# A change to a kernel

A Trainium2 kernel in raw Bass. Each change is traced through the code before it is run; then its result is given, and at the end why.

## The inputs

From the reference program:

~~~python
D_MODEL = 1024
BATCH = 1
SEQ = 256
DEPTH = 1
SSD_INNER = D_MODEL
SSD_HEAD_DIM = 64
SSD_HEADS = SSD_INNER // SSD_HEAD_DIM
SSD_GROUPS = 4
SSD_STATE = 128
SSD_CHUNK = 128
SSD_CONV = 4
SSD_BC = SSD_GROUPS * SSD_STATE
SSD_CONV_CH = SSD_INNER + 2 * SSD_BC
DT_MIN = 0.001
DT_MAX = 0.1
ATT_HEAD_DIM = 64
ATT_HEADS = D_MODEL // 128
ATT_INNER = ATT_HEADS * ATT_HEAD_DIM
Q_BLOCK = 128
N_GROUPS = 4
EXPERTS_PER_GROUP = 4
N_EXPERTS = N_GROUPS * EXPERTS_PER_GROUP
TOP_K = 2
EXPERT_FF = D_MODEL // 2
IN_SIZES = (SSD_INNER, SSD_CONV_CH, SSD_HEADS, ATT_INNER, ATT_INNER, ATT_INNER, ATT_HEADS, D_MODEL, D_MODEL)
N_IN = sum(IN_SIZES)
N_MOD = 6
DEEPNORM_ALPHA = (2 * DEPTH) ** 0.25
DEEPNORM_BETA = (8 * DEPTH) ** -0.25
LN_EPS = 1e-5
DEPTH_2 = 2
HEAD_DIM = 64
ROPE_THETA = 10000.0
NORM_EPS = 1e-6
QUERY_BLOCK = 128
N_MEM = 256
SWA_HEADS = 8
SWA_KV_HEADS = 2
SWA_WINDOW = 128
NSA_HEADS = 8
NSA_KV_GROUPS = 2
NSA_CMP_BLOCK = 32
NSA_CMP_STRIDE = 16
NSA_SEL_BLOCK = 64
def setup_inputs(seed=0):
    out = dict(first_inputs(seed))
    for name, value in second_inputs(seed + 1).items():
        if name != "x":
            out[name + "_2"] = value
    return out
def setup_inputs(seed=0):
    import zlib
    import numpy as np
    out = dict(_drawn_inputs(seed))
    spreads = {}
    factors = {'b_mod': 3.553,
     'conv_b': 5.441,
     'd_skip': 3.688,
     'ssd_norm_w': 4.55,
     'b_router_group': 6.046,
     'b_router_expert': 8.0,
     'swa_sinks_2': 3.651,
     'nsa_pe_k_2': 8.0,
     'mla_q_norm_2': 3.851,
     'norm_xattn_2': 3.464}
    for name, (base, spread) in spreads.items():
        noise = np.random.default_rng([zlib.crc32(name.encode()), seed]).standard_normal(out[name].shape)
        drawn = base * np.exp(spread * noise) if base else spread * noise
        out[name] = jnp.asarray(drawn.astype(out[name].dtype))
    for name, factor in factors.items():
        out[name] = (out[name] * factor).astype(out[name].dtype)
    return out
~~~

## The kernel

This version passes the check below. Parts that the changes do not touch are left out, as marked.

~~~python
from contextlib import ExitStack
import numpy as np
import concourse.bass as bass
from concourse import mybir
F32 = mybir.dt.float32
F32R = mybir.dt.float32r
I32 = mybir.dt.int32
ALU = mybir.AluOpType
ACT = mybir.ActivationFunctionType
AX_X = mybir.AxisListType.X
P = 128
SEQ = 256
TB = SEQ // P
D = 1024
KD = D // P
HALF = 512
# ... lines 17 to 19 left out
SSD_HEADS, SSD_P, SSD_GROUPS, SSD_N = 16, 64, 4, 128
SSD_R = SSD_HEADS // SSD_GROUPS
CONV_TILES = (D + 2 * SSD_GROUPS * SSD_N) // P
CONV_K = 4
FOX_HEADS = 8
# ... lines 25 to 35 left out
LAYERS = 2
HEADS, HD = 8, 64
# ... lines 38 to 40 left out
MLA_Q, MLA_KV, MLA_QK, MLA_ROPE = 384, 256, 96, 32
XH, XD = 4, 128
# ... lines 43 to 49 left out
SLOTS = 3
SLOT = KD * HALF
# ... lines 52 to 54 left out
    def __init__(self, ap, full, free, given=0):
        self.ap, self.full, self.free, self.given = ap, full, free, given
        self.start, self.per, self.uses, self.total = {}, {}, {}, given
    def begin(self, part, per_round):
        self.part, self.start[part], self.per[part], self.uses[part] = part, self.total, per_round, []
    def turn(self, name, rnd=0):
# ... lines 61 to 68 left out
    def nth(self, part, name, rnd=0):
        return self.start[part] + rnd * self.per[part] + self.uses[part].index(name) + 1
class Steps:
    def __init__(self, eng, sem):
        self.eng, self.sem, self.base, self.n, self.rnd, self.per = eng, sem, 0, 0, 0, 0
    def begin(self, rnd, per):
        self.n, self.rnd, self.per = 0, rnd, per
    def done(self, ins):
        ins.then_inc(self.sem, 1)
        self.n += 1
    def settle(self):
        self.eng.wait_ge(self.sem, self.base + self.rnd * self.per + self.n)
# ... lines 81 to 83 left out
        self.n, self.rnd, self.per = 0, 0, 0
class Named:
    def __init__(self, sem, **parts):
        self.sem, self.parts, self.start, total = sem, {}, {}, 0
        for part, (rounds, names) in parts.items():
            self.parts[part], self.start[part] = names, total
            total += rounds * len(names)
        self.total = total
    def at(self, part, name, rnd=0):
        names = self.parts[part]
        return self.start[part] + rnd * len(names) + names.index(name) + 1
# ... lines 95 to 102 stand in the diff
                + ["bra", "brb", "brc", "memk", "out0", "out1", "memv", "xq", "xo"]
                + [f"gu{i}" for i in range(KFF // 2)] + [f"fd{i}" for i in range(6)])
# ... lines 105 to 107 left out
SEL_STEPS = [("sel", pp, qb) for pp in range(2) for qb in range(TB)]
WIN_STEPS = [("win", pp, qb) for pp in range(2) for qb in range(TB)]
# ... lines 110 to 116 stand in the diff
    if name.startswith("in"):
        return KD * (IN_AT[int(name[2:]) + 1] - IN_AT[int(name[2:])])
    return (KFF % KF) * D if name == "fd5" else SLOT
# ... lines 120 to 132 left out
    place, at, landed = {}, 0, [0] * SLOTS
    for part, (rounds, names) in PARTS.items():
        per = [0] * SLOTS
# ... lines 136 to 145 left out
PLACE = place_chunks()
LAYER_USES = {"G0": 34, "G1": 34, "S": 27, "P": 27, "O": 44, "X": 28}
LAYER_DVE_STEPS = 132
def two_blocks(nc, t, out):
    with ExitStack() as ctx, nc.allow_non_contiguous_dma(reason="small vectors turned onto partitions"):
        def sb(name, shape, dt=F32):
            return ctx.enter_context(nc.sbuf_tensor(name, shape, dt))
        def sem(name):
            return ctx.enter_context(nc.semaphore(name))
# ... lines 155 to 160 stand in the diff
        ident = sb("ident", [P, P])
# ... lines 162 to 170 left out
        angle = sb("angle", [P, 4, TB, HD // 2])
# ... lines 172 to 177 left out
        bias24 = sb("bias24", [P, SSD_HEADS + FOX_HEADS])
        a_log_b = sb("a_log_b", [P, SSD_HEADS])
        d_skip_b = sb("d_skip_b", [P, SSD_HEADS])
        sp = sb("sp", [P, 6, TB, SSD_HEADS + FOX_HEADS])
        dt_a = sb("dt_a", [P, 5, TB, SSD_HEADS])
# ... lines 183 to 208 left out
        cmp_k = sb("cmp_k", [P, 2 * CMP])
# ... lines 210 to 215 stand in the diff
            assert at + n <= ARENA, (at, shape)
# ... lines 217 to 223 left out
        at = 0
# ... lines 225 to 244 left out
        PAD = SEQ + CONV_K - 1
        BIAS_ROW = P - (len(MOD_CHUNKS) - len(MOD_FIRST)) * (HALF // P)
        xbc_pad = view(at, CONV_TILES, PAD)
# ... lines 248 to 260 left out
        q_t, k_t, v_rows = view(at, 4, SEQ), view(at + 1024, 4, SEQ), view(at + 2048, TB, HALF)
# ... lines 262 to 266 left out
        S_AT = at
# ... lines 268 to 273 left out
        at = 0
# ... lines 275 to 310 left out
        at = S_AT + 3072
# ... lines 312 to 318 left out
        def view_r(name, at, *shape):
            return nc.alloc_sbuf_tensor_at(name, [P, *shape], F32R, offset=arena_at + at * 4)
# ... lines 321 to 326 stand in the diff
        o_high = {"a": view_r("oa_high", ROT_AT + 1024, KF, SEQ), "b": view_r("ob_high", KT_AT, KF, SEQ), "c": view_r("oc_high", KT_AT + 1024, KF, SEQ)}
# ... lines 328 to 335 left out
        S, PT = bank("s", 2, 2), bank("p", 4, 2)
        O, X = bank("o", 6, 1), bank("x", 7, 1)
        G, BANKS = (G0, G1), {"G0": G0, "G1": G1, "S": S, "P": PT, "O": O, "X": X}
# ... lines 339 to 353 left out
        in_c, in_vec = sem("in_c"), sem("in_vec")
# ... lines 355 to 357 left out
        sp_exp, sp_ln, sp_abs, sp_one = sem("sp_exp"), sem("sp_ln"), sem("sp_abs"), sem("sp_one")
        conv_done, conv_tanhed = sem("conv_done"), sem("conv_tanhed")
        angle_ready, sines_ready = sem("angle_ready"), sem("sines_ready")
        sums_exp, forget_ready = sem("sums_exp"), sem("forget_ready")
# ... lines 362 to 370 stand in the diff
        expert_landed = [sem(f"expert_landed_{name}") for name in PAIR_CHUNKS]
# ... lines 372 to 381 left out
        rows = Named(sem("rows_ready"), first=(1, ["h_left", "h_right", "gy", "mg", "h2"]),
# ... lines 383 to 393 left out
        def chunk(eng, part, name, rnd=0):
            slot, count, per = PLACE[part, name]
            eng.wait_ge(landed[slot], count + rnd * per)
            return ring[:, slot, :]
        def keys(w, k, n):
            return w[:, 0:k * n].rearrange("p (k n) -> p k n", n=n)
        block = ctx.enter_context(nc.Block())
        @block.tensor
        def _(pe):
# ... lines 403 to 417 left out
            def turn_rows(tag, pieces, rnd=0, size=P, ready={}):
                for r in range(0, len(pieces), 2):
# ... lines 420 to 423 left out
                    for i, piece in enumerate(pieces[r:r + 2]):
                        for tb in range(TB):
# ... lines 426 to 437 stand in the diff
                for tb in blocks:
                    b = banks_of(part, tag)[tb]
                    claim(b, tag, rnd)
                    both = passes(lhs, w)
                    for k in range(nk):
                        for i, (x, a) in enumerate(both):
                            ins = pe.matmul(b.ap[:, 0:n], x[:, k, tb * P:(tb + 1) * P], a[:, k, lo:lo + n],
                                            start=k == 0 and i == 0, stop=k == nk - 1 and i == len(both) - 1)
                    ins.then_inc(b.full, 1)
                if last:
                    used[part, name] = (b, tag)
            def product_turned(part, name, tag, rhs, w, nk, rnd=0):
                for f in range(4):
                    b = G[f // 2]
                    if f % 2 == 0:
                        claim(b, tag, rnd)
                    for k in range(nk):
                        both = passes(w, rhs)
                        for i, (a, x) in enumerate(both):
                            ins = pe.matmul(b.ap[:, (f % 2) * SEQ:(f % 2 + 1) * SEQ], a[:, k, f * P:(f + 1) * P], x[:, k, :],
                                            start=k == 0 and i == 0, stop=k == nk - 1 and i == len(both) - 1)
                    if f % 2:
                        ins.then_inc(b.full, 1)
                used[part, name] = (G1, tag)
# ... lines 462 to 547 left out
            turn_rows("h", [lambda tb, k=k: h_rows[:, tb, k * P:(k + 1) * P] for k in range(KD)],
                      ready={0: (rows.sem, rows.at("first", "h_left")), 2: (rows.sem, rows.at("first", "h_right"))})
# ... lines 550 to 561 stand in the diff
                pe.wait_ge(b.free, b.nth("first", "v"))
            pe.wait_ge(forget_ready, 1)
# ... lines 564 to 591 left out
            for c in range(TB):
                for g in range(SSD_GROUPS):
                    b = G[g % 2]
                    claim(b, f"seg{c}{g}")
                    for r in range(SSD_R):
                        h = g * SSD_R + r
# ... lines 598 to 604 stand in the diff
            for g in range(SSD_GROUPS):
# ... lines 606 to 612 stand in the diff
# ... lines 613 to 620 left out
# ... lines 621 to 639 stand in the diff
# ... lines 640 to 737 left out
                pe.wait_ge(rows.sem, rows.at("layer", "mix", l))
# ... lines 739 to 746 left out
                pe.wait_ge(rows.sem, rows.at("layer", "lat", l))
# ... lines 748 to 758 left out
                pe.wait_ge(rows.sem, rows.at("layer", "twice", l))
                turn_rows("nsc", [pair(kc_twice, 0, i) for i in range(4)], l)
                pe.wait_ge(rows.sem, rows.at("layer", "swa", l))
# ... lines 762 to 765 left out
                pe.wait_ge(rows.sem, rows.at("layer", "nsa", l))
# ... lines 767 to 772 left out
                pe.wait_ge(rows.sem, rows.at("layer", "blk", l))
# ... lines 774 to 780 left out
                pe.wait_ge(rows.sem, rows.at("layer", "hcv", l))
# ... lines 782 to 800 left out
                    pe.wait_ge(probs.sem, probs.at("layer", tag, l))
# ... lines 802 to 811 left out
                pe.wait_ge(rows.sem, rows.at("layer", "mk", l))
# ... lines 813 to 818 left out
                        pe.wait_ge(rows.sem, rows.at("layer", "ob", l))
# ... lines 820 to 824 left out
                        pe.wait_ge(rows.sem, rows.at("layer", "mem", l))
# ... lines 826 to 829 left out
                pe.wait_ge(rows.sem, rows.at("layer", "merged", l))
# ... lines 831 to 835 left out
                pe.wait_ge(rows.sem, rows.at("layer", "xattn", l))
# ... lines 837 to 846 left out
                pe.wait_ge(rows.sem, rows.at("layer", "ffn", l))
# ... lines 848 to 872 left out
        def _(sync):
# ... lines 874 to 906 left out
            def load(part, name, rnd=0):
# ... lines 908 to 927 left out
                for d, s in zip(dsts, pieces):
                    sync.dma_start(d, s).then_inc(landed[slot], 16)
                last[slot] = (part, name, rnd)
            sync.dma_start(c_col[:, :], t["c"].rearrange("a (p k) -> p (a k)", p=P)).then_inc(in_c, 16)
            for name in FIRST_CHUNKS:
# ... lines 933 to 939 stand in the diff
            def load_pair(p, q):
                for j, name in enumerate(PAIR_CHUNKS):
                    where, count = done_with[name]
# ... lines 943 to 1012 left out
        def _(act):
# ... lines 1014 to 1028 left out
            def copy_turned(part, tag, n, dst, rnd=0, size=P):
                for r in range(n):
                    b = (X, O)[r % 2]
                    d = dst(r)
                    act.wait_ge(b.full, b.nth(part, f"{tag}{r}", rnd))
                    act.activation(d, b.ap[0:size, 0:d.shape[1] * SEQ].rearrange("p (k n) -> p k n", n=SEQ), ACT.Copy).then_inc(b.free, 1)
            def take(part, name, dst, func=ACT.Copy, scale=1.0, rnd=0):
                for i, b in enumerate(banks_of(part, name)):
                    d = dst(i)
                    act.wait_ge(b.full, b.nth(part, name, rnd))
                    src = b.ap[:, 0:d.free_size()]
                    if len(d.shape) == 3:
                        src = src.rearrange("p (a n) -> p a n", n=d.shape[2])
                    act.activation(d, src, func, scale=scale).then_inc(b.free, 1)
# ... lines 1043 to 1050 stand in the diff
                n = chunk_size(name)
                act.activation(high_w[name][:, 0:n], ring[:, slot, 0:n], ACT.Copy).then_inc(high_ready.sem, 1)
# ... lines 1053 to 1073 left out
            def attention(part, steps, rnd=0, filler=None, between={}):
                exp_step(part, steps[0], rnd)
                for n, step in enumerate(steps):
# ... lines 1077 to 1082 left out
                    act.activation(probs_t[:, :, 0:kb, :], PT.ap[:, :].rearrange("p (i b n) -> p i b n", i=4, b=2)[:, :, 0:kb, :], ACT.Copy)\
# ... lines 1084 to 1113 stand in the diff
                b, i = G[tb], int(name[2:])
                act.wait_ge(b.full, b.nth("first", name))
                act.activation(gate_ssd[:, tb, i * HALF:(i + 1) * HALF], b.ap[:, :], ACT.Tanh, scale=0.5).then_inc(b.free, 1)
# ... lines 1117 to 1120 left out
            act.activation(dt_a[:, 4], dt_a[:, 4], ACT.Exp).then_inc(sums_exp, 1)
            act.wait_ge(O.full, O.nth("first", "b_rows"))
            act.activation(b_rows[:, :, :], O.ap[:, :].rearrange("p (g n) -> p g n", n=SSD_N), ACT.Copy).then_inc(O.free, 1)
# ... lines 1124 to 1133 stand in the diff
            copy_turned("first", "mg", 4, lambda r: h_t[:, 2 * r:2 * r + 2, :])
# ... lines 1135 to 1171 left out
                def done(tag):
                    b = banks_of("layer", tag)[1]
                    return b.full, b.nth("layer", tag, l)
                make_high("in1", l, (last_used, l + 1))
                act.wait_ge(x_ready.sem, x_ready.start["layer"] + l)
# ... lines 1177 to 1187 left out
                act.wait_ge(var_ready.sem, var_ready.at("layer", "qn", l))
# ... lines 1189 to 1210 left out
                    act.wait_ge(masked.sem, masked.at("layer", tag, l))
# ... lines 1212 to 1266 left out
        def _(dve):
# ... lines 1268 to 1270 left out
            def across(v, n):
                return v.unsqueeze(1).broadcast_to([v.shape[0], n, v.shape[1]])
# ... lines 1273 to 1278 left out
            def turned_low(tag, tiles, dst, high, rnd, gains=None, whole=None):
                for k in range(tiles):
                    b, i = (X, O)[k // 2 % 2], k % 2
                    if i == 0:
                        dve.wait_ge(x_high.sem, x_high.at("layer", f"{tag}{k // 2}", rnd))
# ... lines 1284 to 1288 left out
                    elif i == 1:
                        ins = dve.tensor_tensor(dst[:, k - 1:k + 1, :], b.ap[:, :].rearrange("p (k n) -> p k n", n=SEQ),
# ... lines 1291 to 1296 stand in the diff
                dve.wait_ge(rstd_ready.sem, rstd_ready.at(part, name, rnd))
# ... lines 1298 to 1392 left out
            def add_modulation(i):
                slot, count, _ = PLACE["first", MOD_CHUNKS[i]]
                w, total = keys(ring[:, slot, :], KD, HALF), mod_cols(i)
                dve.wait_ge(landed[slot], count)
                for k in range(KD):
                    if k == 0:
                        ins = dve.tensor_scalar(total, w[:, k, :], c_act[:, k:k + 1], None, ALU.mult)
                    else:
                        ins = dve.scalar_tensor_tensor(total, w[:, k, :], c_act[:, k:k + 1], total, ALU.mult, ALU.add)
                    if k < KD - 1:
                        st.done(ins)
                        st.settle()
                ins.then_inc(mod_parts, 1)
            def take_modulation(i):
                b = mod_bank(i)
                dve.wait_ge(b.full, b.nth("first", MOD_CHUNKS[i]))
                plus = 0.0 if i // 2 in (0, 3) else 1.0
                dve.tensor_scalar(mod_cols(i), b.ap[:, 0:HALF], plus, None, ALU.add).then_inc(b.free, 1)
# ... lines 1411 to 1416 left out
            for half, name in enumerate(("h_left", "h_right")):
# ... lines 1418 to 1422 left out
                scale_shift(h_rows[:, :, cols], mod[:, 1, cols], mod[:, 0, cols]).then_inc(rows.sem, 1)
            dve.wait_ge(X.full, X.nth("first", "conv_col"))
# ... lines 1425 to 1432 stand in the diff
                st.done(dve.tensor_scalar(angle[:, 2, tb, :], inv_freq[:, :], pos_f[:, tb:tb + 1], None, ALU.mult))
# ... lines 1434 to 1452 left out
            dve.wait_ge(sines_ready, 1)
            hh = HD // 2
            st.done(dve.tensor_copy(rope_c[:, :, 0:hh], angle[:, 1]))
# ... lines 1456 to 1499 stand in the diff
                    for tile in range(4 * c, 4 * c + 4):
# ... lines 1501 to 1511 left out
                ins.then_inc(conv_done, 1)
# ... lines 1513 to 1530 stand in the diff
                    dve.wait_ge(b.full, b.nth("first", f"att{half}"))
# ... lines 1532 to 1559 left out
            for i in range(TB * SSD_GROUPS):
# ... lines 1561 to 1566 stand in the diff
            dve.wait_ge(S.full, S.nth("first", "yo"))
            dve.tensor_tensor(xs[:, 0], S.ap[:, :].rearrange("p (h d) -> p h d", d=SSD_P), over(dt_a[:, 3, 1, :], SSD_P), ALU.mult).then_inc(S.free, 1)
# ... lines 1569 to 1573 left out
# ... lines 1574 to 1579 stand in the diff
                    dve.wait_ge(b.full, b.nth("first", f"so{i}"))
                    dve.scalar_tensor_tensor(gate_ssd[:, tb, cols], gate_ssd[:, tb, cols], 1.0, b.ap[:, :], ALU.add, ALU.mult).then_inc(b.free, 1)
# ... lines 1582 to 1588 stand in the diff
# ... lines 1589 to 1603 left out
# ... lines 1604 to 1609 stand in the diff
            for b in G:
# ... lines 1611 to 1720 left out
# ... lines 1721 to 1731 stand in the diff
                    st.done(dve.tensor_scalar(w2_k[:, i, :], w2[:, 0, :], 0.5, None, ALU.mult))
# ... lines 1733 to 1746 stand in the diff
# ... lines 1747 to 1763 left out
# ... lines 1764 to 1771 stand in the diff
                rope([(by_head(nsa_q[:, tb, :]), by_head(proj[:, tb, C_BQ:C_KC]), tb) for tb in range(TB)]
                     + [(by_head(nsa_k[:, tb, 0:P]), by_head(proj[:, tb, C_KS:C_VS]), tb) for tb in range(TB)]
                     + [(by_head(nsa_k[:, tb, P:]), by_head(proj[:, tb, C_KW:C_VW]), tb) for tb in range(TB)], hh, cos64, sin64).then_inc(rows.sem, 1)
# ... lines 1775 to 1779 left out
                rms_rows("layer", "kvn", MLA_KV, RMS_EPS, lambda tb: proj[:, tb, C_KV:C_KR], lambda tb: lat[:, tb, MLA_Q:], l).then_inc(rows.sem, 1)
# ... lines 1781 to 1787 left out
                dve.wait_ge(rows.sem, rows.at("layer", "nsa", l))
# ... lines 1789 to 1860 left out
                def branch(i):
# ... lines 1862 to 1868 stand in the diff
# ... lines 1869 to 1879 left out
# ... lines 1880 to 1907 stand in the diff
                        x = x_rows[:, tb, half * HALF:(half + 1) * HALF]
# ... lines 1909 to 1915 stand in the diff
                    dve.wait_ge(ff_high_ready, l * (KFF // 2) + c + 1)
                    dve.tensor_tensor(ff_low[:, 2 * c:2 * c + 2, :], v, ff_high[:, 2 * c:2 * c + 2, :].bitcast(F32), ALU.subtract).then_inc(ff_low_ready, 1)
                for c in range(KFF // 2):
                    dve.wait_ge(gate_tanhed, l * (KFF // 2) + c + 1)
                    dve.scalar_tensor_tensor(ff_tmp[:, 2 + c % 2, :], ff_tmp[:, c % 2, :], 1.0, G0.ap[:, :], ALU.add, ALU.mult).then_inc(G0.free, 1)
                    dve.wait_ge(G1.full, G1.nth("layer", f"gu{c}", l))
# ... lines 1922 to 1933 stand in the diff
# ... lines 1934 to 1968 left out
~~~

## The check

Each version is built for the chip and then run in the instruction-level simulator with its race detector on. The run must end, and the outputs must be finite and agree with the reference within bounds. A version can fail by a data race, a semaphore race, a deadlock, NaN or inf, wrong values, a read of memory that it has not written, or a refusal by the build. The simulator fills memory that was never written with NaN and refuses most reads of bytes that still belong to an earlier tile.

## Change 1, to the kernel above

~~~diff
--- before.py
+++ after.py
@@ -95,8 +95,8 @@
 MOD_CHUNKS = [f"mod{i}" for i in range(6 * D // HALF)]
 MOD_FIRST = [MOD_CHUNKS[i] for i in (0, 2, 1, 3)]
 MOD_SUMMED = [0, 2, 8, 9, 10, 11]
-FIRST_CHUNKS = (MOD_FIRST + ["dtf"] + [f"xbc{i}" for i in range(4)] + ["q", "k", "v", "mod8", "z0", "mod9", "z1", "mod10", "ga0", "mod11", "ga1",
-                "gs0", "att", "gs1", "mod4", "so0", "so1", "mod5", "o0", "o1", "mod6", "mod7"])
+FIRST_CHUNKS = (MOD_FIRST + ["dtf"] + [f"xbc{i}" for i in range(4)] + ["q", "k", "v", "z0", "z1", "ga0", "ga1", "mod8", "gs0", "mod9", "att", "gs1",
+                "mod4", "so0", "so1", "mod10", "mod5", "o0", "o1", "mod11", "mod6", "mod7"])
 PAIR_CHUNKS = ["gate0", "up0", "gate1", "up1", "down0", "down1"]
 GATE_CHUNKS = [f"g{i}" for i in range(6)]
 LAYER_CHUNKS = ([f"in{i}" for i in IN_ORDER] + ["g0", "qb", "kvb", "g1", "g2", "cmp", "g3", "g4", "g5"]
@@ -110,7 +110,8 @@
 MLA_STEPS = [("mla", pp, qb) for pp in range(2) for qb in range(TB)]
 X_STEPS = [("x", 0, qb) for qb in range(TB)]
 LAYER_STEPS = SWA_STEPS + CMP_STEPS + SEL_STEPS + WIN_STEPS + MLA_STEPS + X_STEPS
-FILLERS = {("fox", 0, 0): ("gs0", 0), ("swa", 0, 0): "g1", ("sel", 0, 0): "g5"}
+FILLERS = {("fox", 0, 0): ("gs0", 0), ("fox", 0, 1): ("gs0", 1), ("swa", 0, 0): "g1", ("sel", 0, 0): "g5"}
+FIRST_SPLIT = [f"xbc{i}" for i in range(4)] + ["q", "k", "v", "z0", "z1", "ga0", "ga1"]
 SPLIT = [f"in{i}" for i in IN_ORDER] + ["bra", "brb", "brc", "memk", "out0", "out1", "memv", "xq", "xo"] + [f"gu{i}" for i in range(KFF // 2)] + [f"fd{i}" for i in range(6)]
 SPLIT_X = [f"{tag}{i}" for tag, n in (("mix", 4), ("oa", 2), ("ob", 2), ("oc", 2), ("mem", 4), ("mg", 4), ("hx", 4), ("ox", 2), ("hf", 4)) for i in range(n)]
 def chunk_size(name):
@@ -155,6 +156,7 @@
         ring_at = -(-nc.sbuf_base // 32) * 32
         ring = sb("ring", [P, SLOTS, SLOT])
         x_rows = sb("x_rows", [P, TB, D])
+        h_rows_at = -(-nc.sbuf_base // 32) * 32
         h_rows = sb("h_rows", [P, TB, D])
         h_t_at = -(-nc.sbuf_base // 32) * 32
         h_t = sb("h_t", [P, KD, SEQ])
@@ -210,6 +212,7 @@
         arena_at = -(-nc.sbuf_base // 32) * 32
         arena = sb("arena", [P, ARENA])
         ring_r = nc.alloc_sbuf_tensor_at("ring_r", [P, SLOTS, SLOT], F32R, offset=ring_at)
+        first_low = nc.alloc_sbuf_tensor_at("first_low", [P, KD, SEQ], F32R, offset=h_rows_at)
         h_t_r = nc.alloc_sbuf_tensor_at("h_t_r", [P, KD, SEQ], F32R, offset=h_t_at)
         def view(at, *shape):
             n = int(np.prod(shape))
@@ -321,6 +324,9 @@
         early_places = view_r("early_w0", QT_AT + SLOT, SLOT), view_r("early_w1", QT_AT, SLOT)
         late_places = view_r("late_w0", 0, SLOT), view_r("late_w1", LAT_AT, SLOT)
         high_w = {name: (early_places if name.startswith("in") else late_places)[i % 2] for i, name in enumerate(SPLIT)}
+        first_places = view_r("first_w0", S_AT - 2048, SLOT), view_r("first_w1", 0, SLOT)
+        high_w.update({name: first_places[i % 2] for i, name in enumerate(FIRST_SPLIT)})
+        first_high = view_r("first_high", 6 * D + CONV_TILES * SEQ, KD, SEQ)
         mix_high, mix_low = view_r("mix_high", LAT_AT, KD, SEQ), view_r("mix_low", LAT_AT + KD * SEQ, KD, SEQ)
         ROT_AT, KT_AT = QT_AT - 2816, QT_AT + 2048
         o_low = {"a": view_r("oa_low", LAT_AT - 1024, KF, SEQ), "b": view_r("ob_low", SLOT, KF, SEQ), "c": view_r("oc_low", ROT_AT, KF, SEQ)}
@@ -362,9 +368,10 @@
         seg_exp, seg_cut, decay_ready = sem("seg_exp"), sem("seg_cut"), sem("decay_ready")
         conv_ready, xdt_ready = sem("conv_ready"), sem("xdt_ready")
         route_in, route_out = sem("route_in"), sem("route_out")
-        high_ready = Named(sem("high_ready"), layer=(LAYERS, SPLIT))
-        low_ready = Named(sem("low_ready"), layer=(LAYERS, SPLIT))
+        high_ready = Named(sem("high_ready"), first=(1, FIRST_SPLIT), layer=(LAYERS, SPLIT))
+        low_ready = Named(sem("low_ready"), first=(1, FIRST_SPLIT), layer=(LAYERS, SPLIT))
         x_high = Named(sem("x_high"), layer=(LAYERS, SPLIT_X))
+        first_low_ready = sem("first_low_ready")
         ff_high_ready, ff_low_ready = sem("ff_high_ready"), sem("ff_low_ready")
         gate_tanhed, ff_used = sem("gate_tanhed"), sem("ff_used")
         picked_ready, rounds_ready, sums_cleared = sem("picked_ready"), sem("rounds_ready"), sem("sums_cleared")
@@ -426,12 +433,12 @@
                             ins = pe.transpose(b.ap[0:size, i * SEQ + tb * P:i * SEQ + (tb + 1) * P], piece(tb), ident[:, :])
                     ins.then_inc(b.full, 1)
             def weights(part, name, k, n, rnd=0):
-                if part == "layer" and name in SPLIT:
-                    return split_chunk(name, k, n, rnd)
+                if name in (SPLIT if part == "layer" else FIRST_SPLIT):
+                    return split_chunk(name, k, n, rnd, part)
                 return keys(chunk(pe, part, name, rnd), k, n)
-            def split_chunk(name, k, n, rnd):
-                pe.wait_ge(low_ready.sem, low_ready.at("layer", name, rnd))
-                return keys(high_w[name], k, n), keys(ring_r[:, PLACE["layer", name][0], :], k, n)
+            def split_chunk(name, k, n, rnd, part="layer"):
+                pe.wait_ge(low_ready.sem, low_ready.at(part, name, rnd))
+                return keys(high_w[name], k, n), keys(ring_r[:, PLACE[part, name][0], :], k, n)
             def passes(lhs, rhs):
                 return [(lhs[0], rhs[0]), (lhs[0], rhs[1]), (lhs[1], rhs[0])] if isinstance(lhs, tuple) else [(lhs, rhs)]
             def product_rows(part, name, tag, lhs, w, nk, lo, n, rnd=0, last=True, blocks=range(TB)):
@@ -550,12 +557,14 @@
             turned("first", "h", 4)
             w = chunk(pe, "first", "dtf")[:, 0:KD * 24].rearrange("p (k n) -> p k n", n=24)
             product_rows("first", "dtf", "dtf", h_t, w, KD, 0, 24)
-            for name in ["xbc0", "xbc1", "xbc2", "xbc3", "q", "k"]:
-                product_turned("first", name, name, h_t, keys(chunk(pe, "first", name), KD, HALF), KD)
-            for name, i in (("v", None), ("z0", 8), ("z1", 9), ("ga0", 10), ("ga1", 11)):
-                product_rows("first", name, name, h_t, keys(chunk(pe, "first", name), KD, HALF), KD, 0, HALF)
-                if i:
-                    modulation(i)
+            pe.wait_ge(first_low_ready, 1)
+            for name in FIRST_SPLIT:
+                w, x = weights("first", name, KD, HALF), (first_high, first_low)
+                if name in ("v", "z0", "z1", "ga0", "ga1"):
+                    product_rows("first", name, name, x, w, KD, 0, HALF)
+                else:
+                    product_turned("first", name, name, x, w, KD)
+            modulation(8)
             def gate_half(name, tb):
                 product_rows("first", name, name, h_t, keys(chunk(pe, "first", name), KD, HALF), KD, 0, HALF, last=tb == 1, blocks=(tb,))
             for b in G:
@@ -598,7 +607,7 @@
                         ins = pe.matmul(b.ap[:, r * P:(r + 1) * P], dt_a[:, 1, c, h:h + 1].broadcast_to([P, P]), tri[:, 0:P],
                                         start=True, stop=True)
                     ins.then_inc(b.full, 1)
-            gate_half("gs0", 1)
+            gate_half("gs1", 0)
             pe.wait_ge(xdt_ready, 1)
             pe.wait_ge(O.free, O.nth("first", "b_rows"))
             claim(S, "states")
@@ -606,7 +615,8 @@
                 ins = pe.matmul(S.ap[:, g * SEQ:(g + 1) * SEQ], b_rows[:, g, :],
                                 x_end[:, g * SSD_R:(g + 1) * SSD_R, :].rearrange("p h d -> p (h d)"), start=True, stop=True)
             ins.then_inc(S.full, 1)
-            gate_half("gs1", 0)
+            gate_half("gs1", 1)
+            modulation(9)
             for c in range(TB):
                 claim(PT, f"yd{c}")
                 for g in range(SSD_GROUPS):
@@ -621,19 +631,20 @@
             for g in range(SSD_GROUPS):
                 ins = pe.matmul(S.ap[:, g * SEQ:(g + 1) * SEQ], conv[:, 12 + g, P:SEQ], states[:, g, :], start=True, stop=True)
             ins.then_inc(S.full, 1)
-            gate_half("gs1", 1)
             modulation(4)
             pe.wait_ge(rows.sem, rows.at("first", "gy"))
             turn_rows("gy", [lambda tb, k=k: ssd_y[:, tb, k * P:(k + 1) * P] for k in range(KD)])
             turned("first", "gy", 4)
             for name in ["so0", "so1"]:
                 product_rows("first", name, name, y_turned, keys(chunk(pe, "first", name), KD, HALF), KD, 0, HALF)
+            modulation(10)
             modulation(5)
             pe.wait_ge(rows.sem, rows.at("first", "mg"))
             turn_rows("mg", [lambda tb, k=k: gate_att[:, tb, k * P:(k + 1) * P] for k in range(KD)])
             turned("first", "mg", 4)
             for name in ["o0", "o1"]:
                 product_rows("first", name, name, h_t, keys(chunk(pe, "first", name), KD, HALF), KD, 0, HALF)
+            modulation(11)
             modulation(6)
             modulation(7)
             pe.wait_ge(rows.sem, rows.at("first", "h2"))
@@ -933,7 +944,10 @@
                 load("first", name)
             for name, use, rnd in last:
                 where, what = used[name, use]
-                sync.wait_ge(where.full, where.nth(name, what, rnd))
+                if isinstance(where, Bank):
+                    sync.wait_ge(where.full, where.nth(name, what, rnd))
+                else:
+                    sync.wait_ge(where, what(rnd))
             done_with = {"gate0": (expert_used, lambda q: q * 3 + 5), "up0": (M0.full, lambda q: M0.nth("moe", "hidden0", q)),
                          "gate1": (expert_used, lambda q: q * 3 + 6), "up1": (M1.full, lambda q: M1.nth("moe", "hidden1", q)),
                          "down0": (expert_used, lambda q: q * 3 + 7), "down1": (MX.full, lambda q: MX.nth("moe", "out", q))}
@@ -1043,8 +1057,8 @@
             def square_rows(part, name, src, junk, rnd=0):
                 act.activation(junk(0), src(0), ACT.Square, accum_out=square_sum[:, 0:1])
                 act.activation(junk(1), src(1), ACT.Square, accum_out=square_sum[:, 1:2]).then_inc(squares.sem, 1)
-            def make_high(name, rnd, *free):
-                slot, count, per = PLACE["layer", name]
+            def make_high(name, rnd, *free, part="layer"):
+                slot, count, per = PLACE[part, name]
                 act.wait_ge(landed[slot], count + rnd * per)
                 for where, value in free:
                     act.wait_ge(where, value)
@@ -1084,30 +1098,42 @@
                         .then_inc(PT.free, 1)
                     if n in between:
                         between[n]()
-            copy_turned("first", "h", 4, lambda r: h_t[:, 2 * r:2 * r + 2, :])
-            act.wait_ge(angle_ready, 1)
-            act.activation(angle[:, 0:2], angle[:, 0:2], ACT.Sin).then_inc(sines_ready, 1)
+            make_high("xbc0", 0, part="first")
+            for r in range(4):
+                b = (X, O)[r % 2]
+                act.wait_ge(b.full, b.nth("first", f"h{r}"))
+                for dst in (h_t, first_high):
+                    ins = act.activation(dst[:, 2 * r:2 * r + 2, :], b.ap[:, :].rearrange("p (k n) -> p k n", n=SEQ), ACT.Copy)
+                ins.then_inc(b.free, 1)
+            make_high("xbc1", 0, (rows.sem, rows.at("first", "h_right")), part="first")
             def conv_gate(c):
                 act.wait_ge(conv_done, c + 1)
                 act.activation(conv_tanh[:, 4 * c:4 * c + 4, :], conv[:, 4 * c:4 * c + 4, :], ACT.Tanh).then_inc(conv_tanhed, 1)
+            act.wait_ge(sp_abs, 1)
+            act.activation(a_log_b[:, :], a_log_b[:, :], ACT.Exp)
+            act.activation(sp[:, 1], sp[:, 1], ACT.Exp, scale=-1.0).then_inc(sp_exp, 1)
+            act.wait_ge(sp_one, 1)
+            act.activation(sp[:, 3], sp[:, 2], ACT.Ln).then_inc(sp_ln, 1)
+            def take_first(name, *how):
+                take("first", name, *how)
+                if FIRST_SPLIT.index(name) + 2 < len(FIRST_SPLIT):
+                    make_high(FIRST_SPLIT[FIRST_SPLIT.index(name) + 2], 0, part="first")
             for i in range(4):
-                take("first", f"xbc{i}", lambda j, i=i: xbc_pad[:, 4 * i + 2 * j:4 * i + 2 * j + 2, CONV_K - 1:])
+                take_first(f"xbc{i}", lambda j, i=i: xbc_pad[:, 4 * i + 2 * j:4 * i + 2 * j + 2, CONV_K - 1:])
                 if i == 0:
-                    act.wait_ge(sp_abs, 1)
-                    act.activation(a_log_b[:, :], a_log_b[:, :], ACT.Exp)
-                    act.activation(sp[:, 1], sp[:, 1], ACT.Exp, scale=-1.0).then_inc(sp_exp, 1)
-                    act.wait_ge(sp_one, 1)
-                    act.activation(sp[:, 3], sp[:, 2], ACT.Ln).then_inc(sp_ln, 1)
+                    act.wait_ge(angle_ready, 1)
+                    act.activation(angle[:, 0:2], angle[:, 0:2], ACT.Sin).then_inc(sines_ready, 1)
                 else:
                     conv_gate(i - 1)
-            take("first", "q", lambda j: q_t[:, 2 * j:2 * j + 2, :])
+            take_first("q", lambda j: q_t[:, 2 * j:2 * j + 2, :])
             conv_gate(3)
-            take("first", "k", lambda j: k_t[:, 2 * j:2 * j + 2, :])
-            take("first", "v", lambda j: v_rows[:, j, :])
+            take_first("k", lambda j: k_t[:, 2 * j:2 * j + 2, :])
+            take_first("v", lambda j: v_rows[:, j, :])
             for i in range(2):
                 for tb, b in enumerate(G):
                     act.wait_ge(b.full, b.nth("first", f"z{i}"))
                     act.activation(z_silu[:, tb, i * HALF:(i + 1) * HALF], b.ap[:, :], ACT.Tanh, scale=0.5).then_inc(z_tanhed, 1)
+                make_high(f"ga{i}", 0, part="first")
             for i in range(2):
                 take("first", f"ga{i}", lambda tb, i=i: gate_att[:, tb, i * HALF:(i + 1) * HALF], ACT.Tanh, 0.5)
             def take_gate_half(name, tb):
@@ -1124,10 +1150,9 @@
             for i in range(TB * SSD_GROUPS):
                 act.wait_ge(seg_cut, i + 1)
                 act.activation(decay[:, i], decay[:, i], ACT.Exp).then_inc(seg_exp, 1)
-            take_gate_half("gs0", 1)
+            take_gate_half("gs1", 0)
             act.wait_ge(S.full, S.nth("first", "states"))
             act.activation(states[:, :, :], S.ap[:, :].rearrange("p (g n) -> p g n", n=SSD_R * SSD_P), ACT.Copy).then_inc(S.free, 1)
-            take_gate_half("gs1", 0)
             take_gate_half("gs1", 1)
             act.wait_ge(gy_ready, 1)
             square_rows("first", "gy", lambda tb: ssd_y[:, tb, :], lambda tb: z_silu[:, tb, :])
@@ -1291,6 +1316,10 @@
                                                 high[:, k - 1:k + 1, :].bitcast(F32), ALU.subtract)
                     if i == 1:
                         ins.then_inc(b.free, 1)
+            def make_low(name, part="layer", rnd=0):
+                n, slot = chunk_size(name), PLACE[part, name][0]
+                dve.wait_ge(high_ready.sem, high_ready.at(part, name, rnd))
+                dve.tensor_tensor(ring_r[:, slot, 0:n], ring[:, slot, 0:n], high_w[name][:, 0:n].bitcast(F32), ALU.subtract).then_inc(low_ready.sem, 1)
             def rms_rows(part, name, n, eps, src, dst, rnd=0):
                 dve.wait_ge(squares.sem, squares.at(part, name, rnd))
                 dve.tensor_scalar(var_in[:, :], square_sum[:, :], 1.0 / n, eps, ALU.mult, ALU.add).then_inc(var_ready.sem, 1)
@@ -1425,8 +1454,46 @@
             nc_ = CONV_TILES * (CONV_K + 1)
             st.done(dve.tensor_scalar(conv_col[:, 0:nc_], X.ap[:, 0:nc_], 0.5, None, ALU.mult))
             dve.tensor_copy(conv_col[:, nc_:], X.ap[:, nc_:nc_ + KD]).then_inc(X.free, 1)
+            make_low("xbc0", "first")
+            for b, r in ((X, 2), (O, 3)):
+                dve.wait_ge(b.free, b.nth("first", f"h{r}"))
+            dve.tensor_tensor(first_low[:, :, :], h_t[:, :, :], first_high[:, :, :].bitcast(F32), ALU.subtract).then_inc(first_low_ready, 1)
+            dve.wait_ge(in_vec, 16 * 7)
+            for tb, b in enumerate(G):
+                dve.wait_ge(b.full, b.nth("first", "dtf"))
+                dve.tensor_tensor(sp[:, 0, tb, :], b.ap[:, 0:24], bias24[:, :], ALU.add).then_inc(b.free, 1)
+            for b in G:
+                dve.wait_ge(b.free, b.nth("first", "dtf"))
+            st.done(dve.tensor_scalar(sp[:, 0, :, SSD_HEADS:], sp[:, 0, :, SSD_HEADS:], -1.0, None, ALU.mult))
+            st.settle()
+            dve.scalar_tensor_tensor(sp[:, 1], sp[:, 0], -1.0, sp[:, 0], ALU.mult, ALU.max).then_inc(sp_abs, 1)
+            dve.wait_ge(sp_exp, 1)
+            dve.tensor_scalar(sp[:, 2], sp[:, 1], 1.0, None, ALU.add).then_inc(sp_one, 1)
+            dve.wait_ge(sp_one, 1)
+            st.done(dve.tensor_scalar(sp[:, 4], sp[:, 2], -1.0, None, ALU.add))
+            st.settle()
+            st.done(dve.tensor_scalar(sp[:, 5], sp[:, 4], 0.0, None, ALU.is_equal))
+            st.settle()
+            st.done(dve.tensor_tensor(sp[:, 4], sp[:, 4], sp[:, 5], ALU.add))
+            st.settle()
+            st.done(dve.reciprocal(sp[:, 4], sp[:, 4]))
+            st.done(dve.tensor_tensor(sp[:, 5], sp[:, 5], sp[:, 1], ALU.mult))
+            st.settle()
+            st.done(dve.tensor_tensor(sp[:, 4], sp[:, 4], sp[:, 1], ALU.mult))
+            st.settle()
+            dve.wait_ge(sp_ln, 1)
+            st.done(dve.tensor_tensor(sp[:, 3], sp[:, 3], sp[:, 4], ALU.mult))
+            st.settle()
+            st.done(dve.tensor_tensor(sp[:, 3], sp[:, 3], sp[:, 5], ALU.add))
+            st.settle()
+            st.done(dve.scalar_tensor_tensor(sp[:, 5], sp[:, 0], 0.0, sp[:, 3], ALU.max, ALU.add))
+            st.settle()
+            st.done(dve.tensor_copy(dt_a[:, 0], sp[:, 5, :, 0:SSD_HEADS]))
+            st.done(dve.tensor_scalar(sp[:, 5, :, SSD_HEADS:], sp[:, 5, :, SSD_HEADS:], HD ** 0.5, None, ALU.mult))
+            st.settle()
+            dve.scalar_tensor_tensor(dt_a[:, 1], dt_a[:, 0], -1.0, across(a_log_b[:, :], TB), ALU.mult, ALU.mult).then_inc(forget_ready, 1)
+            make_low("xbc1", "first")
             dve.wait_ge(consts, 1)
-            dve.wait_ge(in_vec, 16 * 7)
             st.done(dve.tensor_copy(pos_f[:, :], pos_i[:, :]))
             st.settle()
             for tb in range(TB):
@@ -1456,44 +1523,12 @@
             st.done(dve.tensor_copy(rope_c[:, :, hh:], angle[:, 1]))
             st.done(dve.tensor_scalar(rope_s[:, :, 0:hh], angle[:, 0], -1.0, None, ALU.mult))
             st.done(dve.tensor_copy(rope_s[:, :, hh:], angle[:, 0]))
-            for tb, b in enumerate(G):
-                dve.wait_ge(b.full, b.nth("first", "dtf"))
-                dve.tensor_tensor(sp[:, 0, tb, :], b.ap[:, 0:24], bias24[:, :], ALU.add).then_inc(b.free, 1)
-            for b in G:
-                dve.wait_ge(b.free, b.nth("first", "dtf"))
-            st.done(dve.tensor_scalar(sp[:, 0, :, SSD_HEADS:], sp[:, 0, :, SSD_HEADS:], -1.0, None, ALU.mult))
-            st.settle()
-            dve.scalar_tensor_tensor(sp[:, 1], sp[:, 0], -1.0, sp[:, 0], ALU.mult, ALU.max).then_inc(sp_abs, 1)
-            dve.wait_ge(sp_exp, 1)
-            dve.tensor_scalar(sp[:, 2], sp[:, 1], 1.0, None, ALU.add).then_inc(sp_one, 1)
-            dve.wait_ge(sp_one, 1)
-            st.done(dve.tensor_scalar(sp[:, 4], sp[:, 2], -1.0, None, ALU.add))
-            st.settle()
-            st.done(dve.tensor_scalar(sp[:, 5], sp[:, 4], 0.0, None, ALU.is_equal))
-            st.settle()
-            st.done(dve.tensor_tensor(sp[:, 4], sp[:, 4], sp[:, 5], ALU.add))
-            st.settle()
-            st.done(dve.reciprocal(sp[:, 4], sp[:, 4]))
-            st.done(dve.tensor_tensor(sp[:, 5], sp[:, 5], sp[:, 1], ALU.mult))
-            st.settle()
-            st.done(dve.tensor_tensor(sp[:, 4], sp[:, 4], sp[:, 1], ALU.mult))
-            st.settle()
-            dve.wait_ge(sp_ln, 1)
-            st.done(dve.tensor_tensor(sp[:, 3], sp[:, 3], sp[:, 4], ALU.mult))
-            st.settle()
-            st.done(dve.tensor_tensor(sp[:, 3], sp[:, 3], sp[:, 5], ALU.add))
-            st.settle()
-            st.done(dve.scalar_tensor_tensor(sp[:, 5], sp[:, 0], 0.0, sp[:, 3], ALU.max, ALU.add))
-            st.settle()
-            st.done(dve.tensor_copy(dt_a[:, 0], sp[:, 5, :, 0:SSD_HEADS]))
-            st.done(dve.tensor_scalar(sp[:, 5, :, SSD_HEADS:], sp[:, 5, :, SSD_HEADS:], HD ** 0.5, None, ALU.mult))
-            st.settle()
-            dve.scalar_tensor_tensor(dt_a[:, 1], dt_a[:, 0], -1.0, across(a_log_b[:, :], TB), ALU.mult, ALU.mult).then_inc(forget_ready, 1)
             def conv_gate(c):
                 dve.wait_ge(conv_tanhed, c + 1)
                 u = conv[:, 4 * c:4 * c + 4, :]
                 dve.scalar_tensor_tensor(u, conv_tanh[:, 4 * c:4 * c + 4, :], 1.0, u, ALU.add, ALU.mult).then_inc(conv_ready, 1)
             for c in range(4):
+                make_low(FIRST_SPLIT[c + 2], "first")
                 for b in G:
                     dve.wait_ge(b.free, b.nth("first", f"xbc{c}"))
                 for j in range(CONV_K):
@@ -1513,18 +1548,18 @@
                 if c:
                     conv_gate(c - 1)
             conv_gate(3)
-            add_modulation(8)
+            for name in ["v", "z0", "z1"]:
+                make_low(name, "first")
             for i in range(2):
                 for tb, b in enumerate(G):
                     z = z_silu[:, tb, i * HALF:(i + 1) * HALF]
                     dve.wait_ge(z_tanhed, 2 * i + tb + 1)
                     dve.scalar_tensor_tensor(z, z, 1.0, b.ap[:, :], ALU.add, ALU.mult).then_inc(b.free, 1)
-                take_modulation(8 + i)
-                add_modulation(9 + i)
-            take_modulation(10)
-            add_modulation(11)
-            take_modulation(11)
+                make_low(f"ga{i}", "first")
+            add_modulation(8)
+            take_modulation(8)
             attention("first", FOX_STEPS, lambda s: fox_o[:, s[2], s[1] * SEQ:(s[1] + 1) * SEQ].rearrange("p (r f d) -> p f r d", f=2, d=HD))
+            add_modulation(9)
             for half in range(2):
                 for tb, b in enumerate(G):
                     d = gate_att[:, tb, half * HALF:(half + 1) * HALF]
@@ -1561,6 +1596,7 @@
                 dve.wait_ge(seg_exp, i + 1)
                 dve.tensor_tensor(decay[:, i], decay[:, i], across(cb[:, i, :], SSD_R), ALU.mult).then_inc(decay_ready, 1)
             st.settle()
+            take_modulation(9)
             for c in range(TB):
                 dve.wait_ge(PT.full, PT.nth("first", f"yd{c}"))
                 dve.tensor_tensor(ssd_y[:, c, :], PT.ap[:, :], ssd_y[:, c, :], ALU.add).then_inc(PT.free, 1)
@@ -1574,6 +1610,7 @@
             rms_rows("first", "gy", D, LN_EPS, lambda tb: ssd_y[:, tb, :], lambda tb: ssd_y[:, tb, :]).then_inc(rows.sem, 1)
             take_modulation(4)
             gain_turned("first", "gy", KD, y_turned, conv_col[:, nc_:])
+            add_modulation(10)
             for i in range(2):
                 for tb, b in enumerate(G):
                     cols = slice(i * HALF, (i + 1) * HALF)
@@ -1582,7 +1619,9 @@
             for b in G:
                 dve.wait_ge(b.free, b.nth("first", "so1"))
             dve.tensor_tensor(gate_att[:, :, :], gate_att[:, :, :], gate_ssd[:, :, :], ALU.add).then_inc(rows.sem, 1)
+            take_modulation(10)
             take_modulation(5)
+            add_modulation(11)
             def residual_norm(part, name, gain, shift):
                 st.done(dve.scalar_tensor_tensor(resid[:, :, :], x_rows[:, :, :], ALPHA, resid[:, :, :], ALU.mult, ALU.add))
                 st.settle()
@@ -1604,6 +1643,7 @@
             for i in (6, 7):
                 dve.wait_ge(mod_bank(i).free, mod_bank(i).nth("first", MOD_CHUNKS[i]))
             scale_shift(h_rows[:, :, :], mod[:, 4, :], mod[:, 3, :]).then_inc(rows.sem, 1)
+            take_modulation(11)
             for tb, b in enumerate(G):
                 dve.wait_ge(b.full, b.nth("first", "route"))
                 dve.tensor_tensor(rt[:, tb, :], b.ap[:, 0:N_GROUPS + N_EXPERTS], route_b[:, :], ALU.add).then_inc(b.free, 1)
@@ -1721,11 +1761,6 @@
             st.end()
             with dve.Fori(0, LAYERS) as l:
                 st.begin(l, LAYER_DVE_STEPS)
-                def make_low(name):
-                    n = chunk_size(name)
-                    w = ring[:, PLACE["layer", name][0], 0:n]
-                    dve.wait_ge(high_ready.sem, high_ready.at("layer", name, l))
-                    dve.tensor_tensor(ring_r[:, PLACE["layer", name][0], 0:n], w, high_w[name][:, 0:n].bitcast(F32), ALU.subtract).then_inc(low_ready.sem, 1)
                 dve.wait_ge(in_layer, 16 * 11 + l * (16 * 11))
                 st.done(dve.tensor_scalar(sink_neg[:, :], sink_neg[:, :], -1.0, None, ALU.mult))
                 for i in range(2):
@@ -1733,14 +1768,14 @@
                 st.done(dve.tensor_scalar(w2_v[:, :], w2[:, 1, :], 0.5, None, ALU.mult))
                 dve.wait_ge(X.full, X.nth("layer", "g_col", l))
                 dve.tensor_copy(g_col[:, :], X.ap[:, 0:G_END]).then_inc(X.free, 1)
-                make_low("in1")
+                make_low("in1", rnd=l)
                 rms_rows("layer", "mix", D, RMS_EPS, lambda tb: x_rows[:, tb, :], lambda tb: h_rows[:, tb, :], l).then_inc(rows.sem, 1)
                 dve.wait_ge(X.free, X.nth("layer", "g_col", l))
                 dve.sem_inc(g_col_ready, 1)
                 turned_low("mix", KD, mix_low, mix_high, l, g_col[:, G_MIX:], h_t)
-                make_low("in0")
-                make_low("in2")
-                make_low("in3")
+                make_low("in0", rnd=l)
+                make_low("in2", rnd=l)
+                make_low("in3", rnd=l)
                 def rope(pieces, half, cos, sin):
                     at_t, made = 0, []
                     for dst, src, tb in pieces:
@@ -1764,8 +1799,8 @@
                 for b in G:
                     dve.wait_ge(b.free, b.nth("layer", "in0", l))
                 rope([(by_head(swa_r[:, tb, :]), by_head(proj[:, tb, 0:C_AV]), tb) for tb in range(TB)], hh, cos64, sin64).then_inc(rows.sem, 1)
-                make_low("in4")
-                make_low("in5")
+                make_low("in4", rnd=l)
+                make_low("in5", rnd=l)
                 for b in G:
                     dve.wait_ge(b.free, b.nth("layer", "in4", l))
                 dve.wait_ge(rows.sem, rows.at("layer", "swa", l))
@@ -1862,7 +1897,7 @@
                     return lambda s: branch_g[:, s[2], :].rearrange("p (f a r b) -> p f a r b", f=2, a=2, b=3)[:, :, s[1], :, i]
                 attention("layer", SEL_STEPS + WIN_STEPS, crossed(o_b), l, lambda s: branch(1 if s[0] == "sel" else 2)(s), end=rows.sem)
                 attention("layer", MLA_STEPS, lambda s: o_c[:, s[2], s[1] * SEQ:(s[1] + 1) * SEQ].rearrange("p (i d) -> p i d", d=HD), l,
-                          between={0: lambda: make_low("bra"), 1: lambda: make_low("brb")})
+                          between={0: lambda: make_low("bra", rnd=l), 1: lambda: make_low("brb", rnd=l)})
                 for name in "abc":
                     turned_low(f"o{name}", KF, o_low[name], o_high[name], l)
                 for j, name in enumerate("abc"):
@@ -1880,28 +1915,28 @@
                     if j == 1:
                         st.settle()
                     if j == 0:
-                        make_low("brc")
+                        make_low("brc", rnd=l)
                         rms_rows("layer", "mem", D, RMS_EPS, lambda tb: mem_rows[:, tb, :], lambda tb: mem_rows[:, tb, :], l).then_inc(rows.sem, 1)
                     if j == 1:
                         turned_low("mem", KD, mem_low, mem_high, l, g_col[:, G_MEM:])
-                        make_low("memk")
+                        make_low("memk", rnd=l)
                 ins.then_inc(rows.sem, 1)
-                make_low("out0")
+                make_low("out0", rnd=l)
                 turned_low("mg", KD, h_low, mg_high, l)
-                make_low("out1")
+                make_low("out1", rnd=l)
                 for i in range(2):
                     for tb, b in enumerate(banks_of("layer", f"out{i}")):
                         x = x_rows[:, tb, i * HALF:(i + 1) * HALF]
                         dve.wait_ge(b.full, b.nth("layer", f"out{i}", l))
                         dve.scalar_tensor_tensor(x, b.ap[:, 0:HALF], 0.5, x, ALU.mult, ALU.add).then_inc(b.free, 1)
                     if i == 0:
-                        make_low("memv")
+                        make_low("memv", rnd=l)
                 rms_rows("layer", "xattn", D, RMS_EPS, lambda tb: x_rows[:, tb, :], lambda tb: h_rows[:, tb, :], l).then_inc(rows.sem, 1)
-                make_low("xq")
+                make_low("xq", rnd=l)
                 turned_low("hx", KD, h_low, hx_high, l, g_col[:, G_XATTN:])
-                make_low("xo")
+                make_low("xo", rnd=l)
                 attention("layer", X_STEPS, lambda s: o_a[:, s[2], :].rearrange("p (i d) -> p i d", d=XD), l, None, XD)
-                make_low("gu0")
+                make_low("gu0", rnd=l)
                 turned_low("ox", KF, o_low["x"], o_high["x"], l)
                 for half in range(2):
                     for tb, b in enumerate(banks_of("layer", f"xo{half}")):
@@ -1909,7 +1944,7 @@
                         dve.wait_ge(b.full, b.nth("layer", f"xo{half}", l))
                         dve.tensor_tensor(x, b.ap[:, 0:HALF], x, ALU.add).then_inc(b.free, 1)
                 rms_rows("layer", "ffn", D, RMS_EPS, lambda tb: x_rows[:, tb, :], lambda tb: h_rows[:, tb, :], l).then_inc(rows.sem, 1)
-                make_low("gu1")
+                make_low("gu1", rnd=l)
                 turned_low("hf", KD, h_low, hf_high, l, g_col[:, G_FFN:])
                 def hidden_low(c):
                     v = ff_t[:, 2 * c:2 * c + 2, :]
@@ -1922,12 +1957,12 @@
                     dve.wait_ge(G0.free, G0.nth("layer", f"gu{c}", l))
                     dve.tensor_tensor(ff_t[:, 2 * c:2 * c + 2, :].rearrange("p k n -> p (k n)"), ff_tmp[:, 2 + c % 2, :], G1.ap[:, :], ALU.mult)\
                         .then_inc(G1.free, 1)
-                    make_low(SPLIT[SPLIT.index(f"gu{c}") + 2])
+                    make_low(SPLIT[SPLIT.index(f"gu{c}") + 2], rnd=l)
                     if c:
                         hidden_low(c - 1)
                 hidden_low(KFF // 2 - 1)
                 for c in range(2, 6):
-                    make_low(f"fd{c}")
+                    make_low(f"fd{c}", rnd=l)
                 for tb, b in enumerate((S, PT)):
                     x = x_rows[:, tb, :]
                     dve.wait_ge(b.full, b.nth("layer", "ffd", l))
~~~

### Trace

1. The hunks, in order.
- `FIRST_CHUNKS`: ten products come before the summed modulations; mod8 to mod11 are spread later.
- `FILLERS`, `FIRST_SPLIT`: gs0 block 1 moves into the fox attention; eleven names are to be split.
- `first_low` is an F32R name over `h_rows`; `first_w0`, `first_w1` and `first_high` lie in the arena.
- `high_ready` and `low_ready` gain a first part; `first_low_ready` is new.
- PE: split products, moved `gate_half` and `modulation` calls.
- Sync: the final wait accepts a plain semaphore.
- ACT: `make_high` calls, two copies per turned h, Sin later, gs1,0 moved.
- DVE: `make_low` hoisted, dt block earlier, modulations moved; in the layers only `rnd=l` is added.

2. `first_low` is written over `h_rows`. Can a PE transpose still be reading h? DVE waits `b.free` at `h2` on X and `h3` on O. ACT frees those after `b.full`, which PE raises on the transposes of pieces 4 to 7. The Trainium skill says MATMULs complete in program order, so pieces 0 to 3 are done as well. In the other direction, DVE first writes `xdt`, a view of `h_rows`, after it sees the xs banks full, and `scale_shift(h_rows...)` for h2 follows o0 and o1; PE issues all of these after ga1. The bytes are handed over both ways.

3. ACT writes `h_t` and `first_high` per r, and only the second write carries the increment. ACT runs a strict FIFO, and the increment fires when the second copy finishes. `h_t` for r is the earlier copy from the same bank, with equal shape. DVE reads both after nth h2 on X and h3 on O; r=0 and r=1 come earlier on the same queue. PE's dtf sits behind `turned("first", "h", 4)`. Both operands of `first_low` are therefore written. `first_low_ready` goes to 1 and PE waits for 1 before xbc0; PE reads `first_high` only after that wait, so its writes are covered too.

4. Operand legality: `first_high`, `first_low`, `high_w` and `ring_r` are F32R in SBUF. ACT or DVE writes them under the F32R name, and DVE reads highs through `bitcast(F32)`. `passes` gives three products with both sides F32R. A group has 8*3 = 24 matmuls, `start` on k=0,i=0 and `stop` on k=7,i=2. N is 256 turned, 512 by rows: at most one 2 KiB bank.

5. Weight places alternate: xbc0, xbc2, q, v, z1, ga1 in w0; xbc1, xbc3, k, z0, ga0 in w1. Is one overwritten while PE reads it? `take_first(name)` waits for `full` on name's banks and then makes index+2: xbc0 to xbc2, k (5) to z0 (7), v (6) to z1 (8). `make_high(f"ga{i}")` follows both `z{i}` waits: z0 (7) to ga0 (9), z1 (8) to ga1 (10). Each overwrite follows the last matmul on that place.

6. Semaphore order: ACT makes xbc0, xbc1, xbc2, xbc3, q, k, v, z0, z1, ga0, ga1. DVE lows are xbc0, xbc1, then `FIRST_SPLIT[c + 2]` for c=0..3 (xbc2, xbc3, q, k), then v, z0, z1, ga0, ga1. Both equal FIRST_SPLIT, so values 1 to 11 mean the right chunk. The layer base becomes 11 in both `Named` objects.

7. `make_low` writes the slot in place. It follows `high_ready`, which follows ACT's read and ACT's wait on `landed`. The next load needs `used`, still set by `product_rows` or `product_turned`. No load lands under a reader on the printed lines.

8. `first_w1` covers words 0 to 4096. If the modulation rows lie from 0, as `6*D` in `first_high` suggests, rows 0 and 1 are read for h. xbc1's high waits on `rows.at("first", "h_right")`, after those reads. mod8 and later would start at 4096, and mod4 to mod7 are taken after ga1. The neighbours of `first_w0` and of `first_high` at 10240..12288 are left out, so overlap there cannot be tested.

9. Early deadlock check. ACT makes high xbc0, copies h, makes xbc1, then waits `sp_abs`. DVE reaches `sp_abs` after low xbc0, `first_low` and dtf; PE makes dtf before its `first_low_ready` wait. DVE then waits `sp_exp`, ACT gives it and waits `sp_one`, DVE gives that and ACT gives `sp_ln`. The moved block keeps its `in_vec` wait in front, which covers `bias24` and, through `sp_abs`, ACT's read of `a_log_b`.

10. Sin now follows xbc0's take. DVE issues low xbc1, the angles and `angle_ready` before `sines_ready`, needing nothing from ACT beyond high xbc1. PE's xbc0 needs low 1 and `first_low_ready`, both given. No ring.

11. Conv loop. c=0: low xbc2 needs the high made after take xbc0; `conv_done` becomes 1. ACT i=1 takes xbc1, makes xbc3, and `conv_gate(0)` finds 1. c=1: low xbc3 is available, `conv_done` 2, then DVE `conv_gate(0)` finds `conv_tanhed` 1. c=3: low k needs the high made after take xbc3, which precedes ACT's `conv_gate(2)` needing only 3. ACT `conv_gate(3)` meets `conv_done` 4 before k is taken. Progress holds.

12. Tail of the split: DVE low v, then z0 (its high follows take k), then z1 (after take v, which needs low v, already given). z0: ACT tanh, high ga0; DVE frees G, low ga0. z1 repeats with ga1. PE needs no later low than those. `z_tanhed` reaches 2 then 4.

13. Modulations: mod_parts order stays 0, 2, 8, 9, 10, 11. If slots turn by three, mod9 waits for ga1, att for mod8, mod4 for mod9, mod10 for mod4, o1 for mod10 and mod11 for mod5. Each holder is released before the DVE add that needs the chunk. DVE's add 11 follows take 5, and PE's modulation(5) needs nothing from it. With mod11 now possibly last in its slot, its `used` may be a plain semaphore, which the `isinstance` branch takes.

14. PE issues modulation 11, 6, 7, while DVE does `take_modulation(11)` after waiting for 6 and 7 to be freed. Do 11 and 7 share a bank? If so, PE's claim for 7 would wait for a take that itself waits for 7. `mod_bank` is left out; a separate bank closes it, a shared one hangs. This stays the open risk.

15. gs0 blocks 0 and 1 use G0 and G1 during fox; gs1 waits for gs0 through its slot, released earlier than before. PE order gs1,0, states, gs1,1 matches ACT's order gs1,0, states, gs1,1. The filler dispatch inside ACT's `attention` is left out.

16. DVE steps: the moved dt block keeps its `st.done` and `st.settle` pairs; `conv_col` is settled well before the convolution. In the layers the added argument replaces a captured `l`, with the step count unchanged.

17. The printed lines show no certain fault. The riskiest new access is `first_low` over `h_rows`, closed by `dve.wait_ge(b.free, b.nth("first", f"h{r}"))`. Left over are the bank of modulation 11 (a hang) and unseen arena neighbours (a race). The forecast is a pass with moderate confidence.

Verdict before the run: it passes the check (chance of passing: 62 in 100).

### Result

The version passed the check.

## Why change 1 passed

A near version failed with a data race:

~~~text
RaceCondition: Single-core race (core 0)
READ(bias24) without proper synchronization with prior op WRITE(bias24) that updates in_vec to 16, but this READ only waited on in_vec >= 0. The prior op is SDMA packets on HWDGE queue of Activation (qActDynamicHW) engines 0,1,2,3,4,5,6,7,8,9,10,11,12,13,14,15 (#6 on engine 0).
Prior Instruction I-6040 : ACT DMACopy out=[dt.float32@bias24_set:[[24, 128], [1, 16]]] in=[dt.float32@in_dt_bias_dram_set:[[0, 128], [1, 16]]] queue=qActDynamicHW mode=Copy oob_is_err=True cce_op=AluOpType.bypass single_packet=False ant_dge_precooked=True  update:S[in_vec]+=16
[cut]
~~~

From that version to this one:

~~~diff
--- before.py
+++ after.py
@@ -1459,4 +1459,5 @@
                 dve.wait_ge(b.free, b.nth("first", f"h{r}"))
             dve.tensor_tensor(first_low[:, :, :], h_t[:, :, :], first_high[:, :, :].bitcast(F32), ALU.subtract).then_inc(first_low_ready, 1)
+            dve.wait_ge(in_vec, 16 * 7)
             for tb, b in enumerate(G):
                 dve.wait_ge(b.full, b.nth("first", "dtf"))
@@ -1494,5 +1495,4 @@
             make_low("xbc1", "first")
             dve.wait_ge(consts, 1)
-            dve.wait_ge(in_vec, 16 * 7)
             st.done(dve.tensor_copy(pos_f[:, :], pos_i[:, :]))
             st.settle()
~~~

The easiest place to break was the dt block's move ahead of the angle block. Its first vector operation reads `bias24[:, :]`, which is filled by DMA; the message shows one such `DMACopy` on the Activation queue, writing 16 of the 24 columns and raising `in_vec` by 16. In the old order, the block stood after `dve.wait_ge(in_vec, 16 * 7)`, placed before `pos_f`, so the later position was covered.

The change moves the wait with the block: `dve.wait_ge(in_vec, 16 * 7)` now stands directly before the `dtf` loop, and being earlier on the same queue it also covers `pos_f`.

The near version left that wait after `make_low("xbc1", "first")`. The bias add then ran with no wait on `in_vec`, and the message says exactly this: the READ of `bias24` "only waited on in_vec >= 0". The two printed lines are the whole difference, and the version with the wait passed. The reading instruction's id is cut, but the add is the only printed `bias24` read.

The rule that here the consumer, or an engine whose later signal it waits for, must wait for the DMA's semaphore comes from the message and from the Trainium skill's DMA page, which says only the full count means all data has landed. `sp_abs` comes after the wait, so ACT's read of `a_log_b` is likely covered too, if its load counts on `in_vec`.

On a chip. No chip run of this version is shown, and a pass in the simulator leaves that open.

The trace in hindsight. The forecast was right. Step 9 decided it: it names the moved block's `in_vec` wait and `bias24`, though the closing step picks `first_low` as the riskiest access instead.

Step 1 is false in "ten products come before the summed modulations": the new `FIRST_CHUNKS` puts twelve products before mod8, `dtf` and the eleven names of `FIRST_SPLIT`, and mod0 and mod2, which are also in `MOD_SUMMED`, still come first. No later step uses that count. Step 8 holds as far as the printed lines go: `scale_shift(h_rows[:, :, cols], mod[:, 1, cols], mod[:, 0, cols])` reads rows 0 and 1, and 0 to 4096 words are four rows of 1024, so mod4 to mod7 would also lie under `first_w1`, which the step meets by noting that they are taken after ga1.

The pass settles, in the simulator, step 14's bank question (no hang) and step 8's neighbours (no race reported). Steps 8, 13, 14 and 15 rested on left-out lines: arena offsets, slot placement, `mod_bank` and the filler dispatch.

To carry over. When a block of reads is hoisted on one engine's queue, list every semaphore wait that stood before its old place and check that each operand loaded by DMA, such as `bias24`, still has its full wait before the new first read.
